# A change to a kernel

A Trainium2 kernel in Tile. Each change is traced through the code before it is run; then its result is given, and at the end why.

## The inputs

From the reference program:

~~~python
D_MODEL = 1024
BATCH = 1
SEQ = 1024
DEPTH = 2
N_A_LAYERS = DEPTH // 2
N_B_LAYERS = DEPTH - N_A_LAYERS
SSM_GROUP = 16
SSM_GROUPS = D_MODEL // SSM_GROUP
SSM_STATE = 64
DT_MIN = 0.001
DT_MAX = 0.1
HEAD_DIM = 64
HEADS_PER_GROUP = D_MODEL // HEAD_DIM
DILATED_GROUPS = ((128, 1), (512, 4), (2048, 16))
N_DIL = len(DILATED_GROUPS)
BAND = DILATED_GROUPS[0][0] // DILATED_GROUPS[0][1]
MAX_DIL = max(d for _, d in DILATED_GROUPS)
ATT_WIDTH = N_DIL * HEADS_PER_GROUP * HEAD_DIM
MERGED_WIDTH = HEADS_PER_GROUP * HEAD_DIM
NEG_BIG = -1e30
REL_BUCKETS = 32
REL_MAX_DIST = 2048
D_FF = 2816
CONV_WIDTH = 3
DN_ALPHA = (2.0 * DEPTH) ** 0.25
DN_BETA = (8.0 * DEPTH) ** -0.25
LN_EPS = 1e-5
kernel_name = 'yoco_s5_dilated_attn_deepnorm_trunk'
~~~

The reference program's inputs, by name, type and shape:

~~~text
x: float32 [1, 1024, 1024]
s5_lam_re: float32 [1, 64, 64]
s5_lam_im: float32 [1, 64, 64]
s5_log_dt: float32 [1, 64]
s5_b_re: float32 [1, 64, 64, 16]
s5_b_im: float32 [1, 64, 64, 16]
s5_c_re: float32 [1, 64, 16, 64]
s5_c_im: float32 [1, 64, 16, 64]
s5_d: float32 [1, 64, 16]
s5_w_glu: float32 [1, 1024, 1024]
s5_b_glu: float32 [1, 1024]
s5_w_out: float32 [1, 1024, 1024]
attn_w_kv: float32 [1024, 6144]
attn_w_q: float32 [1, 1024, 3072]
attn_w_out: float32 [1, 1024, 1024]
rel_bias: float32 [32, 48]
ffn_w_up: float32 [2, 1024, 5632]
ffn_conv_w: float32 [2, 3, 5632]
ffn_conv_b: float32 [2, 5632]
ffn_w_down: float32 [2, 2816, 1024]
ln_gain: float32 [2, 2, 1024]
ln_bias: float32 [2, 2, 1024]
~~~

## The kernel

This version passes the check below. Parts that the changes do not touch are left out, as marked.

~~~python
import math
from contextlib import ExitStack
import numpy as np
import concourse.bass as bass
import concourse.tile as tile
from concourse import mybir
from concourse.bass import ds, ts
F32 = mybir.dt.float32
F32R = mybir.dt.float32r
I32 = mybir.dt.int32
AF = mybir.ActivationFunctionType
ALU = mybir.AluOpType
# ... lines 13 to 15 left out
P = 128
D = 1024
T = 1024
# ... lines 19 to 23 left out
class Pool:
    def __init__(self, net, pool, bufs):
        self.net, self.pool, self.bufs = net, pool, bufs
    def tile(self, shape, dt, tag, name=None):
        bufs = self.bufs[tag] if tag in self.bufs else self.bufs["other"]
        return self.pool.tile(shape, dt, tag=tag, name=self.net.nm(name or tag), bufs=bufs)
class Net:
    def __init__(self, tc, ctx, a, out):
        self.tc, self.nc, self.a, self.out = tc, tc.nc, a, out
        self.ctx = ctx
        self.n = 0
    def pool(self, name, ctx=None, space=None, **bufs):
        kw = {} if space is None else {"space": space}
        p = (ctx or self.ctx).enter_context(self.tc.tile_pool(name=name, bufs=1, **kw))
        return Pool(self, p, bufs)
# ... lines 39 to 41 left out
    def persistent(self):
        nc, tc = self.nc, self.tc
        self.cp = self.pool("cp", other=1)
        self.ident = self.cp.tile([P, P], F32, "ident")
        self.lnT = self.cp.tile([P, 4, 2, KT], F32, "lnT")
        self.small = self.pool("small", other=3, fac=8)
# ... lines 48 to 50 left out
    def weight_pools(self, nw, nraw):
        self.rawp = self.pool("rawp", raw=nraw)
        self.wp = self.pool("wp", w=nw)
    def wload(self, src, pool=None, tag="w"):
        nc = self.nc
        pool = pool or self.wp
        raw = self.rawp.tile([P, D], F32, "raw", "raw")
        nc.sync.dma_start(raw[:], src)
        hi = pool.tile([P, D], F32R, tag, "wh")
        lo = pool.tile([P, D], F32R, tag, "wl")
        self.split(raw[:], hi[:], lo[:])
        return hi, lo
    def split(self, x, hi, lo, eng=None):
        nc = self.nc
        nc.scalar.copy(hi, x)
        (eng or nc.vector).tensor_tensor(out=lo, in0=x, in1=hi.bitcast(F32), op=ALU.subtract)
# ... lines 67 to 73 left out
    def type1(self, ps, w, xT, halves=(0, 1)):
# ... lines 75 to 81 left out
    def ln_stats(self, acc):
        nc, sp = self.nc, self.small
        st = sp.tile([P, 2, 6], F32, "st")
        for h in range(2):
            nc.vector.bn_stats(out=st[:, h, :], in_=acc[:, h * 512 : h * 512 + 512])
        mv = sp.tile([P, 2], F32, "mv")
        nc.vector.bn_aggr(out=mv[:], in_=st[:])
        v = sp.tile([P, 1], F32, "v")
        nc.vector.tensor_scalar(out=v[:], in0=mv[:, 1:2], scalar1=EPS, scalar2=None, op0=ALU.add)
        s = sp.tile([P, 1], F32, "s")
        nc.scalar.activation(s[:], v[:], AF.Sqrt)
        r = sp.tile([P, 1], F32, "r")
        nc.vector.reciprocal(r[:], s[:])
        t = sp.tile([P, 1], F32, "t")
        nc.vector.scalar_tensor_tensor(out=t[:], in0=r[:], scalar=r[:], in1=v[:], op0=ALU.mult, op1=ALU.mult)
        nc.vector.tensor_scalar(out=t[:], in0=t[:], scalar1=-0.5, scalar2=1.5, op0=ALU.mult, op1=ALU.add)
        r2 = sp.tile([P, 1], F32, "r2")
        nc.vector.tensor_tensor(out=r2[:], in0=r[:], in1=t[:], op=ALU.mult)
        return mv, r2
    def ln_apply(self, acc):
        mv, r = self.ln_stats(acc)
        self.nc.vector.tensor_scalar(
            out=acc[:], in0=acc[:], scalar1=mv[:, 0:1], scalar2=r[:], op0=ALU.subtract, op1=ALU.mult
        )
    def ln_affine(self, acc, gb, eng):
        eng.tensor_tensor(out=acc[:], in0=acc[:], in1=gb[0][:], op=ALU.mult)
        eng.tensor_tensor(out=acc[:], in0=acc[:], in1=gb[1][:], op=ALU.add)
    def ln_final(self, acc, gb, tt):
        nc = self.nc
        mv, r = self.ln_stats(acc)
        nc.vector.scalar_tensor_tensor(
            out=acc[:], in0=acc[:], scalar=mv[:, 0:1], in1=gb[0][:], op0=ALU.subtract, op1=ALU.mult
        )
        if tt < 6:
            nc.scalar.mul(acc[:], acc[:], r[:])
# ... lines 117 to 121 left out
    def load_gb(self, pool, i, tag="x"):
        r = []
        for j in range(2):
            t = pool.tile([P, D], F32, tag, "gb")
            self.nc.sync.dma_start(t[:], self.a["ln"][i, j : j + 1, :].broadcast_to([P, D]))
            r.append(t)
        return r
    def to_T(self, accs, hf, li, xp, tmp):
        nc = self.nc
        res = []
        for k in range(KT):
            ps = self.psp.tile([P, 512], F32, "tp")
# ... lines 134 to 136 left out
            if k % 2 == 0:
                two = tmp[0].tile([P, 2, 512], F32, tmp[1], "tmp")
# ... lines 139 to 147 left out
    def ffn(self, l, accs, hT, xp, wd_pool, first_half, after):
# ... lines 149 to 154 left out
        def start(ft, halves=(0, 1)):
            w = self.wload(a["w_up"][l, ft])
            ps = self.psp.tile([P, T], F32, "mm", "up")
            self.type1(ps, w, hT, halves)
            return w, ps
        def up(f):
# ... lines 161 to 182 left out
            hi = xp.tile([P, T], F32R, "x", "ah")
            lo = xp.tile([P, T], F32R, "x", "al")
            self.split(vf, hi[:], lo[:])
            return hi, lo
        def load_down(c, pool, tag):
            return [self.wload(a["w_down"][l, f], pool=pool, tag=tag) for f in c]
        def down(ws, aT, first, last):
            for tt in range(8):
                ps = self.psp.tile([P, D], F32, "mm", "dn")
                sl = slice(tt * P, tt * P + P)
                for i, (w, x) in enumerate(zip(ws, aT)):
                    ah, al = x[0][:, sl], x[1][:, sl]
                    for (l_, wi) in ((ah, 0), (ah, 1), (al, 0)):
                        for h in range(2):
                            nc.tensor.matmul(
                                ps[:, h * 512 : h * 512 + 512], l_, w[wi][:, h * 512 : h * 512 + 512],
                                start=(i == 0 and l_ is ah and wi == 0),
                                stop=(i == len(ws) - 1 and l_ is al),
# ... lines 201 to 214 left out
        for i in range(nch):
            c = list(range(i * CH, i * CH + CH))
            aT = [up(f) for f in c]
            if i == nch - 1:
                ws = load_down(prev[0], wd_pool, "wd") + load_down(c, self.xp, "x")
                down(ws, prev[1] + aT, first=False, last=True)
# ... lines 221 to 223 left out
NG = 3
LB = 384
def bias_onehot():
    oh = np.zeros((64, NG, LB), np.float32)
    for g, dil in enumerate((1, 4, 16)):
# ... lines 229 to 239 left out
def t5_bucket(dist):
# ... lines 241 to 243 left out
    dd = np.float32(max(dist, 1))
    large = exact + int(np.array(np.log(dd / exact) / math.log(2048 / exact) * (32 - exact)).astype(np.int64))
    return min(large, 31)
def attn_bias_rows(net, pool, ps1):
# ... lines 248 to 253 left out
    net.brow = net.dp.tile([NG, 16, LB], F32, name="brow")
    for g in range(NG):
        raw = pool.tile([P, 2, 512], F32, "s", "oh")
        nc.sync.dma_start(raw[0:64, 0, 0:LB], a["onehot"][:, g])
        ps = ps1.tile([P, 512], F32, "t", "bps")
        nc.tensor.matmul(ps[0:32, 0:LB], rb[:, g, :], raw[0:64, 0, 0:LB], start=True, stop=True)
        nc.scalar.copy(raw[0:16, 1, 0:LB], ps[0:16, 0:LB])
        nc.sync.dma_start(net.brow[g], raw[0:16, 1, 0:LB])
def attn_bias(net):
    net.bscr = []
    for g in range(NG):
        scr = net.dp.tile([16, P, LB], F32, name=f"bscr{g}")
        net.nc.gpsimd.dma_start(scr[:], net.brow[g].unsqueeze(1).broadcast_to([16, P, LB]))
        net.bscr.append(scr)
def skew(scr, h0, q0, qstep, nq):
    ap = scr[:]
    off = ap.offset + h0 * P * LB + q0 * (LB - 1) + 127
    return bass.AP(ap.tensor, off, [[qstep * (LB - 1), nq], [P * LB, 2], [1, 256]])
def tok_cols(xh, g, j):
    if g == 0:
        q = (j % 4) * P
        return slice(q, q + P)
    return slice(j // 2, 512, 4)
def tile_half(g, j):
    return j // 4 if g == 0 else j % 2
def value_tile(net, blk, j, hT, ws, ps, st):
    nc, g = net.nc, blk // 2
    hf = tile_half(g, j)
    for k in range(KT):
        x = hT[k][hf]
        cols = tok_cols(x, g, j)
        wh, wl = (w[:, (k % 2) * 512 : (k % 2) * 512 + 512] for w in ws[k // 2])
        net.mm3(ps, x[:, 0, cols], x[:, 1, cols], wh, wl, k == 0, k == KT - 1)
    (nc.scalar.copy if j % 2 else nc.vector.tensor_copy)(st.rearrange("p a b -> p (a b)"), ps)
    h0 = 4 * (blk % 2)
# ... lines 289 to 300 stand in the diff
    for blk in range(2 * NG):
# ... lines 302 to 308 stand in the diff
            value_tile(net, blk, j, hT, ws, ps[:], st[:])
    net.oscr = net.dp.tile([8, P, T], F32, name="oscr")
    nxt = Pair(net, 0, hT, ap)
    nxt.proj(0)
    for hp in range(8):
        pair = nxt
        for g in range(NG):
            if g:
                pair.proj(g)
            pair.scores(g)
        if hp < 7:
            nxt = Pair(net, hp + 1, hT, ap)
            nxt.proj(0)
        oT = pair.output()
    row = [[net.xp.tile([P, 2, 512], F32R, "x", "gT") for k in range(KT)] for _ in range(2)]
    for k in range(KT):
        if k < 7:
            raw = net.rawp.tile([P, T], F32, "raw", "oraw")
            nc.sync.dma_start(raw[:], net.oscr[k])
        else:
            raw = oT
        for hf in range(2):
            x = row[hf][k]
            net.split(raw[:, hf * 512 : hf * 512 + 512], x[:, 0, :], x[:, 1, :], nc.gpsimd if k < 7 else nc.vector)
    return [[row[hf][k] for hf in range(2)] for k in range(KT)]
def proj(net, w, hT, g, isq, ap):
    nc = net.nc
    wh = w[0][:].rearrange("p (k c) -> p k c", k=KT)
    wl = w[1][:].rearrange("p (k c) -> p k c", k=KT)
    X = [ap.tile([P, T], F32R, "q", "qs") for _ in range(2)]
    kl = None if isq else [ap.tile([P, T], F32R, "q", "kl") for _ in range(2)]
    for hf in range(2):
        sl = slice(hf * 512, hf * 512 + 512)
        ps = net.psA.tile([P, 512], F32, "mm", "qk")
# ... lines 343 to 369 stand in the diff
        nc = net.nc
        self.net, self.hp, self.hT, self.ap = net, hp, hT, ap
        self.qk = {}
        self.bt = ap.tile([P, NG, 2, 256], F32, "bt", "bt")
        for r in range(4):
            nc.sync.dma_start(self.bt[32 * r : 32 * r + 32, 0], skew(net.bscr[0], 2 * hp, r, 4, 32))
        for g in (1, 2):
            nc.sync.dma_start(self.bt[:, g], skew(net.bscr[g], 2 * hp, 0, 1, P))
    def proj(self, g):
        net, hp = self.net, self.hp
        self.qk[g] = [
# ... lines 381 to 387 stand in the diff
            self.st1 = sp.tile([P, 2, 2, 8], F32, "st1", "st1")
            self.st4 = sp.tile([P, 2, 2, 8], F32, "st4", "st4")
            self.mg = sp.tile([P, 2, 2, 8], F32, "mg", "mg")
        p1, p4, st1, mg = self.p1, self.p4, self.st1, self.mg
        q, k = self.qk[g]
        def ttr(out, s, b, m):
            nc.vector.tensor_tensor_reduce(
                out=out, in0=s, in1=b, scale=1.0, scalar=-3.0e38, op0=ALU.add, op1=ALU.max, accum_out=m
            )
        def smm(out, h, qs, ks):
            qx, kv = q[0][h], [k[0][h][:], k[1][h][:]]
            if isinstance(ks, int):
                kv = [x.rearrange("p (n r q) -> p n r q", n=2, r=4)[:, :, ks, :] for x in kv]
            else:
                kv = [x[:, ks] for x in kv]
            for i in range(2):
                nc.tensor.matmul(out, qx[:, qs], kv[i], start=(i == 0), stop=(i == 1))
        for h in range(2):
            if g == 0:
                for j in range(4):
                    ps = net.psS.tile([P, 512], F32, "s", "s")
                    for t in range(2):
                        n = 2 * j + t
                        lo = 128 if n == 0 else 0
                        o = ps[:, 256 * t + lo : 256 * t + 256]
                        smm(o, h, slice(n * P, n * P + P), slice((n - 1) * P + lo, n * P + P))
                    for t in range(2):
                        n = 2 * j + t
                        lo = 128 if n == 0 else 0
                        ttr(p1[h][:, n, lo:], ps[:, 256 * t + lo : 256 * t + 256], bt[:, 0, h, lo:], st1[:, h, 0, n : n + 1])
                nm = sp.tile([P, 8], F32, "nm1", "nm1")
                nc.vector.tensor_scalar(out=nm[:], in0=st1[:, h, 0], scalar1=-1.0, scalar2=None, op0=ALU.mult)
                for n in range(8):
                    x = p1[h][:, n, 128 if n == 0 else 0 :]
                    nc.scalar.activation(x, x, AF.Exp, bias=nm[:, n : n + 1], accum_out=st1[:, h, 1, n : n + 1])
            else:
                ps = net.psS.tile([P, 512], F32, "s", "s")
                for r in range(4):
                    sl = slice(r * P, r * P + P)
                    smm(ps[:, r * P : r * P + P], h, sl, sl)
                for r in range(4):
                    ttr(p4[h][:, r, (g - 1) * P : g * P], ps[:, r * P : r * P + P], bt[:, g, h, P:], mg[:, g - 1, h, 2 * r : 2 * r + 1])
                for j in range(2):
                    ps = net.psS.tile([P, 512], F32, "s", "s")
                    for t in range(2):
                        r = 2 * j + t
                        smm(ps[:, t * 256 : t * 256 + 256], h, slice(512 + r * P, 640 + r * P), r)
                    for t in range(2):
                        r = 2 * j + t
                        ttr(p4[h][:, r, g * 256 : g * 256 + 256], ps[:, t * 256 : t * 256 + 256], bt[:, g, h, :], mg[:, g - 1, h, 2 * r + 1 : 2 * r + 2])
# ... lines 438 to 444 stand in the diff
        for c, x in self.tiles4(h):
            nc.scalar.activation(x, x, AF.Exp, bias=nm[:, c : c + 1], accum_out=st4[:, 1, c : c + 1])
# ... lines 447 to 491 stand in the diff
        for g in range(NG):
# ... lines 493 to 506 stand in the diff
            for i, b in enumerate(blocks):
                nc.tensor.transpose(ps[:, i * P : i * P + P], b, net.ident[:])
            t = ap.tile([P, 512], F32, "pt", "pt")
            net.evn += 1
            (nc.scalar.copy if net.evn % 2 else nc.vector.tensor_copy)(t[:, :n], ps[:, :n])
            return t
        def pv(o, pieces):
            for v, oc, pt, st, sp_ in pieces:
                for h in range(2):
                    nc.tensor.matmul(
                        o[64 * h : 64 * h + 64, oc], v[:, 64 * h : 64 * h + 64], pt[h], start=st, stop=sp_
                    )
        o = net.psO.tile([P, T], F32, "o", "o")
        for b0, b1 in ((0, 2), (4, 6), (1, 3), (5, 7)):
            pt = []
            for h in range(2):
                bl = []
                for b in (b0, b1):
                    bl.append(p1[h][:, b, 128:256])
                    if b < 7:
                        bl.append(p1[h][:, b + 1, 0:128])
                pt.append(transposed(bl))
            for i, b in enumerate((b0, b1)):
                v = V[0][:, b, :]
                c = i * 256
                st, last = b in (0, 4), b in (3, 7)
                if b == 3:
                    pieces = [(v, slice(384, 512), [t[:, c : c + P] for t in pt], False, True),
                              (v, slice(512, 640), [t[:, c + P : c + 256] for t in pt], False, False)]
                else:
                    w = 128 if b == 7 else 256
                    pieces = [(v, slice(b * P, b * P + w), [t[:, c : c + w] for t in pt], st, last)]
                pv(o, pieces)
        oT = ap.tile([P, T], F32, "oT", "oT")
        nc.scalar.copy(
            oT[:].rearrange("p (n i r) -> p n r i", n=8, r=4), o[:].rearrange("p (n r i) -> p n r i", n=8, r=4)
        )
        o = net.psO.tile([P, T], F32, "o", "o")
        for j in range(2):
            for r in (2 * j, 2 * j + 1):
                pt = [transposed([p4[h][:, r, 0:128], p4[h][:, r, 256:384], p4[h][:, r, 128:256], p4[h][:, r, 512:640]]) for h in range(2)]
                for g in (1, 2):
                    pv(o, [(V[g][:, 2 * r, :], slice(r * 256, r * 256 + 256), [t[:, (g - 1) * 256 : g * 256] for t in pt],
                            g == 1 and r == 2 * j, False)])
            pt = [transposed([p4[h][:, r, g * 256 + 128 : g * 256 + 256] for r in (2 * j, 2 * j + 1) for g in (1, 2)]) for h in range(2)]
            for i, r in enumerate((2 * j, 2 * j + 1)):
                for g in (1, 2):
                    c = (2 * i + g - 1) * P
                    pv(o, [(V[g][:, 2 * r + 1, :], slice(r * 256 + 128, r * 256 + 256), [t[:, c : c + P] for t in pt],
                            False, i == 1 and g == 2)])
        nc.vector.tensor_tensor(
            out=oT[:].rearrange("p (n q r) -> p n q r", n=2, r=4),
            in0=oT[:].rearrange("p (n q r) -> p n q r", n=2, r=4),
            in1=o[:].rearrange("p (r n q) -> p n q r", r=4, n=2),
            op=ALU.add,
        )
        if self.hp < 7:
            nc.sync.dma_start(net.oscr[self.hp], oT[:])
        return oT
def setup(net, ctx):
    net.psA = net.pool("psA", ctx, PSUM, mm=2)
# ... lines 568 to 574 stand in the diff
CS = (4.166664568298827e-2, -1.388731625493765e-3, 2.443315711809948e-5)
def half_pi_parts():
    r, parts = math.pi / 2, []
    for _ in range(3):
        e = math.floor(math.log2(r)) - 7
        p = math.floor(r / 2.0**e) * 2.0**e
        parts.append(p)
        r -= p
    return parts + [r]
class S5:
    def __init__(self, net, sp, cs, psv, ps1):
        self.net, self.nc = net, net.nc
        self.sp, self.cs, self.psv, self.ps1 = sp, cs, psv, ps1
    def t(self, name="c", dt=F32):
        return self.cs.tile([P, 32], dt, "c32", name)
    def ts(self, x, s1, op0, s2=None, op1=None, e=None):
        o = self.t()
        (e or self.nc.vector).tensor_scalar(
            out=o[:], in0=x[:], scalar1=s1, scalar2=s2, op0=op0, **({"op1": op1} if op1 else {})
        )
        return o
    def tt(self, x, y, op, e=None):
        o = self.t()
        (e or self.nc.vector).tensor_tensor(out=o[:], in0=x[:], in1=y[:], op=op)
        return o
    def fma(self, x, s, y, e=None):
        if e is self.nc.gpsimd:
            return self.tt(self.ts(x, s, ALU.mult, e=e), y, ALU.add, e)
        o = self.t()
        self.nc.vector.scalar_tensor_tensor(out=o[:], in0=x[:], scalar=s, in1=y[:], op0=ALU.mult, op1=ALU.add)
        return o
    def rnd(self, x, s, b=0.0, e=None):
        if b:
            x, s = self.ts(x, s, ALU.mult, b, ALU.add, e), 1.0
        return self.ts(self.ts(x, s, ALU.mult, MAGIC, ALU.add, e), MAGIC, ALU.subtract, e=e)
# ... lines 610 to 620 left out
    def together(*gens):
        res, left = [None] * len(gens), list(enumerate(gens))
# ... lines 623 to 630 left out
    def g_exp(self, x):
        x = self.ts(x, -170.0, ALU.max, 170.0, ALU.min); yield
        k = self.ts(x, 1.0 / math.log(2.0), ALU.mult, MAGIC, ALU.add); yield
        k = self.ts(k, MAGIC, ALU.subtract); yield
# ... lines 635 to 637 left out
        k1 = self.ts(k1, MAGIC, ALU.subtract); yield
        p = self.ts(r, 1.0 / 5040, ALU.mult); yield
        k2 = self.tt(k, k1, ALU.subtract); yield
# ... lines 641 to 652 left out
    def g_sincos(self, th):
        q = self.ts(th, 2.0 / math.pi, ALU.mult, MAGIC, ALU.add); yield
        q = self.ts(q, MAGIC, ALU.subtract); yield
# ... lines 656 to 660 left out
        m = self.ts(m, MAGIC, ALU.subtract); yield
# ... lines 662 to 680 left out
        cn = self.tt(c1, s2, ALU.subtract); yield
        return self.tt(s1, c2, ALU.add), cn
    def g_den(self, lr, li):
# ... lines 684 to 687 left out
        self.nc.vector.reciprocal(rd[:], a[:])
        return rd
    def g_coeff(self, sn, cn, mag, lr, li, rd):
        m, a, sb = ALU.mult, ALU.add, ALU.subtract
# ... lines 692 to 696 left out
        x1 = self.tt(nr, lr, m); yield
        x4 = self.tt(nr, li, m); yield
        cr = self.tt(x1, x2, a); yield
        ci = self.tt(x3, x4, sb); yield
# ... lines 701 to 707 left out
    def load_params(self):
# ... lines 709 to 713 left out
        raw = self.s("braw")
        self.bb = [raw[:, i].rearrange("p (m c) -> p m c", c=16) for i in range(2)]
        self.cc = [cs.tile([P, 32, 16], F32, f"c{n}") for n in "ri"]
        for i, n in enumerate(("re", "im")):
# ... lines 718 to 721 left out
        self.eye = cs.tile([P, 16], F32, "eye")
        nc.sync.dma_start(self.eye[:], a["eye16"])
    def params(self):
        net, nc, cs = self.net, self.nc, self.cs
# ... lines 726 to 728 left out
        nc.scalar.mul(self.neg[:], net.ident[:], -1.0)
# ... lines 730 to 739 left out
        nc.gpsimd.tensor_tensor(
            out=self.de[:], in0=self.eye[:].unsqueeze(1).broadcast_to([P, 8, 16]),
            in1=self.dd[:].unsqueeze(2).broadcast_to([P, 8, 16]), op=ALU.mult,
# ... lines 743 to 749 left out
        self.tmp[e2] = [rt[:, i] for i in range(2)]
        x = cs.tile([P, 2, 32], F32, "rot0")
        nc.scalar.copy(x[:, 0], cn[:])
        nc.scalar.mul(x[:, 1], sn[:], -1.0)
# ... lines 754 to 759 left out
        for i, x in enumerate((cn, sn)):
# ... lines 761 to 763 left out
        nc.scalar.mul(self.npi[:], self.pw[:, 1], -1.0)
        self.raw, self.bb = self.bb, [cs.tile([P, 32, 16], F32, f"nb{n}") for n in "ri"]
        self.inputs(0, 8)
    def inputs(self, m0, m1):
        e, ms, sh = self.nc.vector, slice(m0, m1), [P, m1 - m0, 16]
        t = [x[:, : 16 * sh[1]].rearrange("p (m c) -> p m c", c=16) for x in self.big[0]]
        raw, nb = [x[:, ms] for x in self.raw], [x[:, ms] for x in self.bb]
        cb = [c[:, ms].unsqueeze(2).broadcast_to(sh) for c in self.co]
        e.tensor_tensor(out=t[0], in0=raw[0], in1=cb[0], op=ALU.mult)
        e.tensor_tensor(out=t[1], in0=raw[1], in1=cb[1], op=ALU.mult)
        e.tensor_tensor(out=nb[0], in0=t[0], in1=t[1], op=ALU.subtract)
        e.tensor_tensor(out=t[0], in0=raw[0], in1=cb[1], op=ALU.mult)
        e.tensor_tensor(out=t[1], in0=raw[1], in1=cb[0], op=ALU.mult)
        e.scalar_tensor_tensor(out=nb[1], in0=t[0], scalar=-1.0, in1=t[1], op0=ALU.mult, op1=ALU.subtract)
    def small_temps(self, shape, e):
        n = math.prod(shape)
        v = [x[:, : 2 * n].rearrange("p (a n) -> p a n", a=2) for x in self.tmp[e]]
        return [x.rearrange("p a (m k) -> p a m k", k=shape[-1]) for x in v] if len(shape) > 1 else v
    def powers(self, w, top, e):
        self.together(self.g_powers(w, top, e))
    def g_powers(self, w, top, e):
        n = 1
        while n <= top:
            t = self.small_temps((32, n), e)
            y = [w[:, i, :, n : n + 1].broadcast_to([P, 32, n]) for i in range(2)]
# ... lines 789 to 800 left out
    def g_cmul(self, o, x, y, t, eng, conj=False):
        e = eng.tensor_tensor
        sh = [P, 2] + list(x.shape[2:])
        yr, yi = ((y[:, 0], y[:, 1]) if not isinstance(y, list) else y)
        e(out=t[0], in0=x, in1=yr.unsqueeze(1).broadcast_to(sh), op=ALU.mult); yield
        e(out=t[1], in0=x, in1=yi.unsqueeze(1).broadcast_to(sh), op=ALU.mult); yield
        e(out=o[:, 0], in0=t[0][:, 0], in1=t[1][:, 1], op=ALU.add if conj else ALU.subtract); yield
        e(out=o[:, 1], in0=t[0][:, 1], in1=t[1][:, 0], op=ALU.subtract if conj else ALU.add); yield
    def g_cmulp(self, o, x, y, t, eng):
        e = eng.tensor_tensor
        e(out=t[0], in0=x[0], in1=y[0], op=ALU.mult); yield
        e(out=t[1], in0=x[1], in1=y[1], op=ALU.mult); yield
        e(out=o[0], in0=t[0], in1=t[1], op=ALU.subtract); yield
# ... lines 814 to 816 left out
    def s(self, name):
        return self.sp.tile([P, 2, 512], F32, "s", name)
# ... lines 819 to 821 left out
    def st_load(self, j):
        U = self.sp.tile([P, 1024], F32, "u", "U")
        self.nc.sync.dma_start(U[:], self.net.a["u"][:, j * 1024 : j * 1024 + 1024])
        self.S[j]["U"] = U
    def st_c0(self, j):
        S, ps_ = self.S[j], slice(4 * j, 4 * j + 4)
        S["W3"] = [self.sp.tile([P, 4, 9, 16], F32, "w3") for _ in range(2)]
        bz = self.bz[j % 2]
        for i in range(2):
            self.nc.scalar.copy(S["W3"][i][:, :, 0], self.cc[i][:, ps_, :])
            for g in range(2):
                s = slice(64 * g, 64 * g + 64)
                self.nc.scalar.copy(bz[s, i, :, g, :], self.bb[i][s, 4 * j : 4 * j + 4, :])
    def st_w3(self, j, eng):
        ps_ = slice(4 * j, 4 * j + 4)
        pk = [self.pw[:, i, ps_, 1:].unsqueeze(3).broadcast_to([P, 4, 8, 16]) for i in range(2)]
        ck = [w[:, ps_, :].unsqueeze(2).broadcast_to([P, 4, 8, 16]) for w in self.cc]
        t3 = self.big[0 if eng is self.nc.vector else 1]
        t3 = [t[:, :512].rearrange("p (m k c) -> p m k c", m=4, k=8) for t in t3]
        self.cmulp([w[:, :, 1:] for w in self.S[j]["W3"]], ck, pk, t3, eng)
    def st_ra(self, j, eng):
        S, ps_ = self.S[j], slice(4 * j, 4 * j + 4)
        S["R"] = R = self.s("R")
        rb = [self.rb[:, i, ps_, 0:8].unsqueeze(2).broadcast_to([P, 4, 8, 8]) for i in range(2)]
        ra = [self.ra[:, i, ps_, 0:8].unsqueeze(3).broadcast_to([P, 4, 8, 8]) for i in range(2)]
        t = self.big[0 if eng is self.nc.vector else 1]
        t = [x[:, :256].rearrange("p (m a b) -> p m a b", m=4, a=8) for x in t]
        o = [x[:, :, 0:8] for x in self.planes(R, "p (m a b) -> p m a b", m=4, a=16)]
        self.cmulp(o, rb, ra, t, eng)
    def st_rq(self, j):
        S = self.S[j]
        S["q"] = q = self.sp.tile([P, 2, 2, 4, 64], F32, "rq")
        r = S["R"][:].rearrange("p i (m a c) -> p i m a c", m=4, a=2)
        for m in range(4):
            for i in range(2):
                self.nc.scalar.mul(q[:, i, :, m], r[:, :, m, 0], self.ra[:, i, 4 * j + m, 8:9])
    def st_rb(self, j, eng):
        S, q = self.S[j], self.S[j]["q"]
        r = S["R"][:].rearrange("p i (m a c) -> p i m a c", m=4, a=2)
        eng.tensor_tensor(out=r[:, 0, :, 1], in0=q[:, 0, 0], in1=q[:, 1, 1], op=ALU.subtract)
        eng.tensor_tensor(out=r[:, 1, :, 1], in0=q[:, 0, 1], in1=q[:, 1, 0], op=ALU.add)
    def st_r8(self, j):
        nc, ps_ = self.nc, slice(4 * j, 4 * j + 4)
        r8 = self.sp.tile([P, 512], F32, "r8")
        r8v = r8[:].rearrange("p (m c) -> p m c", m=4)
        nc.gpsimd.memset(r8v[:, :, 0:1], 0.0)
        nc.scalar.copy(r8v[:, :, 1:], self.r8[:, ps_].unsqueeze(2).broadcast_to([P, 4, P - 1]))
        self.S[j]["r8"] = r8
    def st_wt(self, j):
        net, nc, ps_, S = self.net, self.nc, slice(4 * j, 4 * j + 4), self.S[j]
        pat, kw = "p (m s c) -> p m s c", dict(m=4, s=8)
        pk = [w.unsqueeze(3).broadcast_to([P, 4, 8, 16]) for w in (self.pw[:, 0, ps_, 0:8], self.npi[:, ps_, 0:8])]
        bk = [w[:, ps_, :].unsqueeze(2).broadcast_to([P, 4, 8, 16]) for w in self.bb]
# ... lines 875 to 881 left out
    def st_w1(self, j):
        net, nc, S = self.net, self.nc, self.S[j]
        x = S["wt"]
        W1 = self.s("W1")
        for i in range(2):
# ... lines 887 to 893 left out
            nc.scalar.copy(W1[:, i], ps[:])
        S["W1"] = W1
    def st_w2(self, j):
        nc, S = self.nc, self.S[j]
        ps = self.ps1.tile([P, 512], F32, "t", "mr")
# ... lines 899 to 905 left out
        ms = self.sp.tile([P, P], F32, "ms")
        nc.scalar.copy(ms[:], ps[:, 0:P])
        S["ms"] = ms
    def st_ms(self, j):
# ... lines 910 to 914 left out
        W2 = self.sp.tile([P, 8, P], F32, "w2")
# ... lines 916 to 920 left out
    def st_v(self, j):
        S = self.S[j]
        ps = self.psv.tile([P, 2, 512], F32, "v")
# ... lines 924 to 930 left out
    def st_scan(self, j):
        nc, S = self.nc, self.S[j]
        G, R = self.s("G"), S["R"]
        t = [x[:].rearrange("p (a n) -> p a n", a=2) for x in self.big[0]]
        self.cmul(G[:], S["v"][:], R[:], t, nc.vector, conj=True)
# ... lines 936 to 940 left out
        w = [x[:, :, 0:511] for x in (G[:], R[:], t[0], t[1])]
# ... lines 942 to 944 left out
    def st_y(self, j):
        nc, S = self.nc, self.S[j]
        Y = self.sp.tile([P, 1024], F32, "Y")
        ps = self.psv.tile([P, 2, 512], F32, "v", "y")
        for q in range(4):
# ... lines 950 to 954 left out
            for i in range(2):
                for h in range(2):
                    r = slice(64 * h, 64 * h + 64)
# ... lines 958 to 968 left out
    def st_t(self, j):
        net, nc, S = self.net, self.nc, self.S[j]
        S["o"] = [self.xp.tile([P, 2, 512], F32R, "x", "yT") for _ in range(2)]
        S["p"] = []
        for b in range(2):
# ... lines 974 to 978 left out
            for hf in range(2):
                hi, _, src = self.halves(S, b, hf)
                nc.scalar.copy(hi, src)
    def halves(self, S, b, hf):
        src = S["p"][b][:].rearrange("p (t c) -> p c t", t=4)[:, 64 * hf : 64 * hf + 64, :]
        x = S["o"][hf]
        hi, lo = (x[:, i, :].rearrange("p (c t) -> p c t", t=8)[:, :, 4 * b : 4 * b + 4] for i in range(2))
        return hi, lo, src
    def st_lo(self, j):
        S = self.S[j]
        for b in range(2):
            for hf in range(2):
                hi, lo, src = self.halves(S, b, hf)
                self.nc.vector.tensor_tensor(out=lo, in0=src, in1=hi.bitcast(F32), op=ALU.subtract)
    def run(self, xp, hT):
# ... lines 994 to 996 left out
        self.big = [[self.sp.tile([P, n], F32, f"tmp{e}{i}") for i in range(2)] for e, n in enumerate((1024, 512))]
        self.tmp = {nc.vector: [self.sp.tile([P, 1024], F32, "Y", "tmp2")[:] for _ in range(2)]}
# ... lines 999 to 1004 left out
    def emit(self):
        nc, pool = self.nc, self.nc.gpsimd
        zero = self.sp.tile([P, 8, P], F32, "w2", "zero")
# ... lines 1008 to 1059 left out
def glu(net, yT, pool, gp):
# ... lines 1061 to 1064 left out
    for f in range(KT):
        w = net.wload(a["w_glu"][f])
        ps = net.psp.tile([P, T], F32, "mm", "z")
# ... lines 1068 to 1072 left out
        for hf in range(2):
            sl = slice(hf * 512, hf * 512 + 512)
            y = yT[f][hf]
            nc.vector.tensor_tensor(out=t[:, sl], in0=y[:, 0, :].bitcast(F32), in1=y[:, 1, :].bitcast(F32), op=ALU.add)
            nc.vector.tensor_tensor(out=t[:, sl], in0=t[:, sl], in1=s[:, sl], op=ALU.mult)
            g = gp.tile([P, 2, 512], F32R, "y", "gT")
            net.split(t[:, sl], g[:, 0, :], g[:, 1, :])
# ... lines 1080 to 1082 left out
def out_proj(net, w, gT, load, accp, middle):
    nc = net.nc
    accs = []
    for tts in ((0, 1, 2), (3, 4, 5), (6, 7)):
# ... lines 1087 to 1089 left out
        pss = [net.psp.tile([P, D], F32, "mm", "wo") for _ in tts]
        for k in range(KT):
            wh, wl = net.wload(w[k])
            for tt, ps in zip(tts, pss):
                g, q = gT[k][tt // 4], tt % 4
                lh, ll = (g[:, i, q * P : q * P + P] for i in range(2))
                for h in range(2):
                    sl = slice(h * 512, h * 512 + 512)
                    net.mm3(ps[:, sl], lh, ll, wh[:, sl], wl[:, sl], k == 0, k == KT - 1)
        for tt, ps in zip(tts, pss):
            nc.vector.scalar_tensor_tensor(
                out=accs[tt][:], in0=accs[tt][:], scalar=ALPHA, in1=ps[:], op0=ALU.mult, op1=ALU.add
            )
            net.ln_apply(accs[tt])
        if 3 in tts:
            middle(accs)
    return accs
def program(tc, a, out):
    nc = tc.nc
    with ExitStack() as ctx:
        net = Net(tc, ctx, a, out)
        net.persistent()
        net.dp = ctx.enter_context(tc.tile_pool(name="dp", bufs=1, space=DRAM))
        xp = net.xp = net.pool("xp", x=16)
        yT = [[None, None] for _ in range(KT)]
        with ExitStack() as c:
            cs = net.pool("s5c", c, c32=31, other=1)
            sp = net.pool("s5", c, s=11, w3=8, w2=3, u=3, Y=2, ms=2, r8=2, rq=1, other=1)
            psv, ps1 = net.pool("psv", c, PSUM, v=2), net.pool("ps1", c, PSUM, t=4)
            s5 = S5(net, sp, cs, psv, ps1)
# ... lines 1120 to 1126 stand in the diff
                with ExitStack() as c:
                    gT = attention(net, hT, setup(net, c), V0)
            with ExitStack() as c:
                net.psp = net.pool(f"ps{l}", c, PSUM, mm=3, tp=2)
                accp = net.pool(f"acc{l}", c, acc=8)
                hT = [[None, None] for _ in range(KT)]
                def transposed(hf, li, tmp):
                    for k, t in enumerate(net.to_T(accs, hf, li, xp, tmp)):
                        hT[k][hf] = t
                with ExitStack() as c2:
                    gp = net.pool(f"g{l}", c2, y=16, sig=2)
                    def middle(accs):
                        for k, t in enumerate(net.to_T(accs, 0, 2 * l, xp, (gp, "sig"))):
                            hT[k][0] = t
                    if l == 0:
                        gT = glu(net, yT, gp, gp)
                        attn_bias(net)
                        def load(acc, tt):
                            nc.sync.dma_start(acc[:], a["x"][tt * P : tt * P + P, :])
                    else:
                        gb = net.load_gb(gp, 1, "y")
                        def load(acc, tt):
                            nc.sync.dma_start(acc[:], h1[tt * P : tt * P + P, :])
                            net.ln_affine(acc, gb, nc.gpsimd)
                    accs = out_proj(net, a["w_out0" if l == 0 else "w_out1"], gT, load, accp, middle)
                with ExitStack() as c2:
                    fp = net.pool(f"f{l}", c2, x=14, wd=4)
                    def first_half():
                        if True:
                            transposed(1, 2 * l, (fp, "x"))
# ... lines 1157 to 1175 left out
def feature_tiles(w):
    k, n = w.shape
    return w.reshape(k // P, P, n // P, P).transpose(2, 1, 0, 3).reshape(n // P, P, k)
def layout(i):
    g = lambda n: np.asarray(i[n])
    o = {}
    x = g("x")[0]
    o["x"] = x
    o["u"] = x.reshape(P, 8, 64, 16)[:, ::-1].transpose(1, 3, 2, 0).reshape(P, 64 * P)
    pl = lambda v: v.reshape(32, 2, 64).transpose(1, 2, 0).reshape(P, 32)
    o["lam_re"], o["lam_im"] = pl(g("s5_lam_re")[0]), pl(g("s5_lam_im")[0])
    o["log_dt"] = pl(np.broadcast_to(g("s5_log_dt")[0][:, None], (64, 64)))
    mat = lambda v: v.reshape(32, 2, 64, 16).transpose(1, 2, 0, 3).reshape(P, 32, 16)
    o["b_re"], o["b_im"] = mat(g("s5_b_re")[0]), mat(g("s5_b_im")[0])
    o["c_re"], o["c_im"] = (mat(g(n)[0].transpose(0, 2, 1)) for n in ("s5_c_re", "s5_c_im"))
    o["d_skip"] = g("s5_d")[0].reshape(8, P).T
    o["b_glu"] = g("s5_b_glu")[0].reshape(KT, P).T
    o["w_glu"] = feature_tiles(g("s5_w_glu")[0])
    o["w_out0"] = g("s5_w_out")[0].reshape(KT, P, D)
    o["w_out1"] = g("attn_w_out")[0].reshape(KT, P, D)
    kv = g("attn_w_kv")
    qk = lambda w: feature_tiles(w).reshape(NG, 8, P, D).transpose(1, 0, 2, 3)
    o["w_q"], o["w_k"] = qk(g("attn_w_q")[0]), qk(kv[:, : NG * D])
    o["w_v"] = kv[:, NG * D :].reshape(4, 2, P, 6, 512).transpose(3, 0, 2, 1, 4).reshape(6, 4, P, D)
    o["rel_bias"] = g("rel_bias")
    o["w_up"] = np.stack([feature_tiles(w) for w in g("ffn_w_up")])
    o["w_down"] = g("ffn_w_down").reshape(2, NF, P, D)
    cw = np.concatenate([g("ffn_conv_w"), g("ffn_conv_b")[:, None]], axis=1)
    o["convT"] = cw.reshape(2, 4, 2 * NF, P).transpose(0, 3, 1, 2)
    ln = np.stack([g("ln_gain").reshape(4, D), g("ln_bias").reshape(4, D)], axis=1)
    o["ln"] = ln
# ... lines 1207 to 1212 stand in the diff
    import concourse.bacc as bacc
    from concourse.bass_utils import run_bass_kernel_spmd
    arrays = layout(inputs)
    nc = bacc.Bacc("TRN2", target_bir_lowering=False, num_devices=1)
    a = {
        k: nc.dram_tensor(f"in_{k}", v.shape, mybir.dt.from_np(v.dtype), kind="ExternalInput").ap()
        for k, v in arrays.items()
    }
    out = nc.dram_tensor("out", (T, D), F32, kind="ExternalOutput").ap()
    with tile.TileContext(nc, schedule_with_timeline_sim=True) as tc:
        program(tc, a, out)
    r = run_bass_kernel_spmd(nc, [{f"in_{k}": v for k, v in arrays.items()}], core_ids=[0])
    return r.results[0]["out"].reshape(1, T, D)
~~~

## The check

Each version is built for the chip and then run in the instruction-level simulator with its race detector on. The run must end, and the outputs must be finite and agree with the reference within bounds. A version can fail by a data race, a semaphore race, a deadlock, NaN or inf, wrong values, a read of memory that it has not written, or a refusal by the build. The simulator fills memory that was never written with NaN and refuses most reads of bytes that still belong to an earlier tile. Tile gives a tile its slot at its first write; tiles of one tag take their slots in the order in which the code first writes them, while other ready work may be reordered; a deadlock over slots is found when the kernel is built.

## Change 1, to the kernel above

~~~diff
--- before.py
+++ after.py
@@ -289,12 +289,12 @@
     nc.sync.dma_start(net.vscr[g, h0 : h0 + 4, :, j, :].rearrange("h p c -> p h c"), st)
 def values_first(net, hT, pool):
     net.vscr = net.dp.tile([NG, 8, P, 8, P], F32, name="vscr")
-    ws = [net.wload(net.a["w_v"][0, i], **({"pool": pool, "tag": "x"} if i == 3 else {})) for i in range(4)]
+    ws = [net.wload(net.a["w_v"][0, i], **({"pool": pool, "tag": "x"} if i > 1 else {})) for i in range(4)]
     for j in range(4):
         ps = net.psp.tile([P, T], F32, "mm", "v0")
         st = pool.tile([P, 8, P], F32, "x", "vs")
         value_tile(net, 0, j, hT, ws, ps[:, 0:512], st[:, 0:4])
-    return ws[:3]
+    return ws[:2]
 def attention(net, hT, ap, ws):
     nc = net.nc
     net.evn = 0
@@ -302,7 +302,7 @@
         if blk:
             ws = [net.wload(net.a["w_v"][blk, i], **({"pool": ap, "tag": "q"} if i < 3 else {})) for i in range(4)]
         else:
-            ws = ws + [net.wload(net.a["w_v"][0, 3], pool=ap, tag="q")]
+            ws = ws + [net.wload(net.a["w_v"][0, i], pool=ap, tag="q") for i in (2, 3)]
         for j in range(8) if blk else range(4, 8):
             ps = net.psA.tile([P, 512], F32, "mm", "v")
             st = ap.tile([P, 4, P], F32, "pt", "vs")
@@ -343,27 +343,31 @@
         for k in range(KT):
             x = hT[k][hf]
             net.mm3(ps[:], wh[:, k, :], wl[:, k, :], x[:, 0, :], x[:, 1, :], k == 0, k == KT - 1)
-        tmp = ap.tile([P, 512], F32, "qt", "qt")
-        if g == 0:
-            o, i = tmp[:], ps[:]
-            if isq:
-                o = o.rearrange("p (n r i) -> p n r i", n=4, r=4)
-                i = i.rearrange("p (n i r) -> p n r i", n=4, r=4)
+        hi, lo = (ap.tile([P, 512], F32R, "qt", n) for n in ("qh", "ql"))
+        def view(t, src):
+            if g == 0 and not isq:
+                return t
+            if g == 0:
+                return t.rearrange("p (n i r) -> p n r i" if src else "p (n r i) -> p n r i", n=4, r=4)
+            return t.rearrange("p (q r) -> p r q" if src else "p (r q) -> p r q", r=4)
+        i, h_, l_ = view(ps[:], True), view(hi[:], False), view(lo[:], False)
+        if isq:
+            nc.scalar.copy(h_, i)
+            nc.vector.tensor_tensor(out=l_, in0=i, in1=h_.bitcast(F32), op=ALU.subtract)
         else:
-            o = tmp[:].rearrange("p (r q) -> p r q", r=4)
-            i = ps[:].rearrange("p (q r) -> p r q", r=4)
-        if isq:
-            nc.scalar.mul(o, i, 0.125)
-        else:
-            nc.scalar.copy(o, i)
+            nc.scalar.mul(h_, i, 0.125)
+            nc.vector.scalar_tensor_tensor(
+                out=l_, in0=i, scalar=0.125, in1=h_.bitcast(F32), op0=ALU.mult, op1=ALU.subtract
+            )
         for h in range(2):
-            r, o = slice(64 * h, 64 * h + 64), slice(64 - 64 * h, 128 - 64 * h)
-            hi = X[h][r, sl]
-            nc.scalar.copy(hi, tmp[r])
-            if not isq:
-                nc.scalar.copy(X[h][o, sl], tmp[r])
-            for lo in [X[h][o, sl]] if isq else [kl[h][r, sl], kl[h][o, sl]]:
-                nc.gpsimd.tensor_tensor(out=lo, in0=tmp[r], in1=hi.bitcast(F32), op=ALU.subtract)
+            r = slice(64 * h, 64 * h + 64)
+            for c in range(2):
+                o = slice(64 * c, 64 * c + 64)
+                if isq:
+                    nc.sync.dma_start(X[h][o, sl].bitcast(F32), (lo if c else hi)[r].bitcast(F32))
+                else:
+                    nc.sync.dma_start(X[h][o, sl].bitcast(F32), hi[r].bitcast(F32))
+                    nc.sync.dma_start(kl[h][o, sl].bitcast(F32), lo[r].bitcast(F32))
     return X, kl
 class Pair:
     def __init__(self, net, hp, hT, ap):
@@ -381,7 +385,7 @@
             proj(net, net.wload(net.a[w][hp, g]), self.hT, g, w == "w_q", self.ap) for w in ("w_q", "w_k")
         ]
     def scores(self, g):
-        net, nc, ap, sp, bt = self.net, self.net.nc, self.ap, self.net.small, self.bt
+        net, nc, ap, sp, bt = self.net, self.net.nc, self.ap, self.net.asp, self.bt
         if g == 0:
             self.p1 = [ap.tile([P, 8, 256], F32, "p1", "p1") for _ in range(2)]
             self.p4 = [ap.tile([P, 4, 768], F32, "p4", "p4") for _ in range(2)]
@@ -438,7 +442,7 @@
                 if g == 2 and self.hp == 7:
                     self.exps(h)
     def exps(self, h):
-        nc, sp, p4, st4 = self.net.nc, self.net.small, self.p4[h], self.st4[:, h]
+        nc, sp, p4, st4 = self.net.nc, self.net.asp, self.p4[h], self.st4[:, h]
         nm = sp.tile([P, 8], F32, "nm4", "nm4")
         nc.vector.tensor_tensor(out=st4[:, 0], in0=self.mg[:, 0, h], in1=self.mg[:, 1, h], op=ALU.max)
         nc.vector.tensor_scalar(out=nm[:], in0=st4[:, 0], scalar1=-1.0, scalar2=None, op0=ALU.mult)
@@ -447,45 +451,60 @@
     def tiles4(self, h):
         p4 = self.p4[h]
         return [(2 * r + n, p4[:, r, 256:768] if n else p4[:, r, 0:256]) for r in range(4) for n in range(2)]
-    def softmax(self, h):
-        nc, sp = self.net.nc, self.net.small
-        p1, st1, st4 = self.p1[h], self.st1[:, h], self.st4[:, h]
-        x1 = sp.tile([P, 2, 8], F32, "x1", "x1")
-        x4 = sp.tile([P, 2, 8], F32, "x4", "x4")
-        for aa in range(4):
-            for r in range(4):
-                A, R = slice(32 * aa, 32 * aa + 32), slice(32 * r, 32 * r + 32)
-                l1 = lambda t, s: t[s].rearrange("p s (n c) -> p s n c", c=4)[:, :, :, aa]
-                l4 = lambda t, s: t[s][:, :, 2 * r : 2 * r + 2]
-                nc.vector.tensor_copy(l4(x4, A), l1(st1, R))
-                nc.vector.tensor_copy(l1(x1, R), l4(st4, A))
-        f1, f4 = self.factor(st1, x1), self.factor(st4, x4)
-        for n in range(8):
-            x = p1[:, n, 128 if n == 0 else 0 :]
-            nc.vector.tensor_scalar(out=x, in0=x, scalar1=f1[:, n : n + 1], scalar2=None, op0=ALU.mult)
-        if self.hp < 7:
-            self.scale4(h, f4, nc.vector)
-        return f4
-    def scale4(self, h, f4, eng):
-        for c, x in self.tiles4(h):
-            eng.tensor_scalar(out=x, in0=x, scalar1=f4[:, c : c + 1], scalar2=None, op0=ALU.mult)
-    def factor(self, st, x):
-        nc = self.net.nc
-        f = lambda s: self.net.small.tile([P, 8], F32, "fac", s)
-        M = f("M")
-        nc.vector.tensor_tensor(out=M[:], in0=st[:, 0], in1=x[:, 0], op=ALU.max)
-        e, ex = f("e"), f("ex")
-        nc.vector.tensor_tensor(out=e[:], in0=st[:, 0], in1=M[:], op=ALU.subtract)
-        nc.vector.tensor_tensor(out=ex[:], in0=x[:, 0], in1=M[:], op=ALU.subtract)
+    def exchange(self, st, n, a, b):
+        net, nc = self.net, self.net.nc
+        bd = net.asp.tile([P, 4, 32], F32, "bd", "bd")
+        nc.vector.tensor_tensor(
+            out=bd[:, :, : 8 * n], in0=st.unsqueeze(1).broadcast_to([P, 4, 8 * n]),
+            in1=net.mask4[:].unsqueeze(2).broadcast_to([P, 4, 8 * n]), op=ALU.mult,
+        )
+        ps = net.psS.tile([P, 512], F32, "s", "x")
+        nc.tensor.matmul(
+            ps[:, : 32 * n], net.eye4[:], bd[:, :, : 8 * n], start=True, stop=True
+        )
+        return ps[:, : 32 * n].rearrange(f"p (c g {a} {b}) -> p g c {a} {b}", c=4, g=n, **({"r": 4} if a == "r" else {"a": 4}))
+    def softmax(self):
+        nc, sp = self.net.nc, self.net.asp
+        t = lambda shape, n: sp.tile([P] + shape, F32, n, n)
+        st1, st4 = self.st1, self.st4
+        x = t([2, 2, 8], "x1")
+        ps = self.exchange(st4[:].rearrange("p h s c -> p (h s c)"), 4, "r", "n")
+        for r in range(4):
+            R = slice(32 * r, 32 * r + 32)
+            nc.vector.tensor_copy(
+                x[R].rearrange("p h s (n a) -> p (h s) a n", a=4), ps[R, :, :, r, :]
+            )
+        M, e, y = t([2, 8], "M"), t([2, 2, 8], "e"), t([2, 2, 8], "y")
+        nc.vector.tensor_tensor(out=M[:], in0=st1[:, :, 0], in1=x[:, :, 0], op=ALU.max)
+        for i, s in enumerate((st1, x)):
+            nc.vector.tensor_tensor(out=e[:, i], in0=s[:, :, 0], in1=M[:], op=ALU.subtract)
         nc.scalar.activation(e[:], e[:], AF.Exp)
-        nc.scalar.activation(ex[:], ex[:], AF.Exp)
-        t = f("t")
-        nc.vector.tensor_tensor(out=t[:], in0=st[:, 1], in1=e[:], op=ALU.mult)
-        nc.vector.tensor_tensor(out=ex[:], in0=x[:, 1], in1=ex[:], op=ALU.mult)
-        nc.vector.tensor_tensor(out=t[:], in0=t[:], in1=ex[:], op=ALU.add)
-        nc.vector.reciprocal(t[:], t[:])
-        nc.vector.tensor_tensor(out=e[:], in0=e[:], in1=t[:], op=ALU.mult)
-        return e
+        for i, s in enumerate((st1, x)):
+            nc.vector.tensor_tensor(out=y[:, i], in0=s[:, :, 1], in1=e[:, i], op=ALU.mult)
+        nc.vector.tensor_tensor(out=M[:], in0=y[:, 0], in1=y[:, 1], op=ALU.add)
+        nc.vector.reciprocal(M[:], M[:])
+        f4 = t([2, 8], "f4")
+        g = t([2, 8], "g4")
+        nc.vector.tensor_tensor(out=g[:], in0=e[:, 1], in1=M[:], op=ALU.mult)
+        ps = self.exchange(g[:].rearrange("p h c -> p (h c)"), 2, "n", "a")
+        f1 = t([2, 8], "f1")
+        nc.vector.tensor_tensor(out=f1[:], in0=e[:, 0], in1=M[:], op=ALU.mult)
+        for a in range(4):
+            A = slice(32 * a, 32 * a + 32)
+            nc.vector.tensor_copy(
+                f4[A].rearrange("p h (r n) -> p h r n", r=4), ps[A, :, :, :, a]
+            )
+        for h in range(2):
+            for n in range(8):
+                p = self.p1[h][:, n, 128 if n == 0 else 0 :]
+                nc.vector.tensor_scalar(out=p, in0=p, scalar1=f1[:, h, n : n + 1], scalar2=None, op0=ALU.mult)
+        for c in range(8):
+            for h in range(2):
+                p = self.tiles4(h)[c][1]
+                if h:
+                    nc.scalar.mul(p, p, f4[:, h, c : c + 1])
+                else:
+                    nc.vector.tensor_scalar(out=p, in0=p, scalar1=f4[:, h, c : c + 1], scalar2=None, op0=ALU.mult)
     def output(self):
         net, nc, ap, p1, p4 = self.net, self.net.nc, self.ap, self.p1, self.p4
         V = []
@@ -493,14 +512,10 @@
             v = ap.tile([P, 8, P], F32, "V", "V")
             nc.sync.dma_start(v[:], net.vscr[g, self.hp])
             V.append(v)
-        for h in range(2):
-            if self.hp < 7:
+        if self.hp < 7:
+            for h in range(2):
                 self.exps(h)
-            f4 = self.softmax(h)
-            if self.hp == 7 and h == 0:
-                self.scale4(h, f4, nc.gpsimd)
-        if self.hp == 7:
-            self.scale4(1, f4, nc.vector)
+        self.softmax()
         def transposed(blocks):
             n = len(blocks) * P
             ps = net.psT.tile([P, 512], F32, "s", "t")
@@ -568,7 +583,12 @@
     net.psS = net.pool("psS", ctx, PSUM, s=4)
     net.psT = net.psS
     net.psO = net.pool("psO", ctx, PSUM, o=1)
-    return net.pool("ap", ctx, q=9, qt=2, V=2, oT=1, p1=2, p4=2, bt=1, pt=4)
+    net.asp = net.pool("asp", ctx, eye4=1, mask4=1, bd=1, x1=1, y=1, g4=1, other=2)
+    net.eye4 = net.asp.tile([P, P], F32, "eye4")
+    net.mask4 = net.asp.tile([P, 4], F32, "mask4")
+    net.nc.sync.dma_start(net.eye4[:], net.a["eye4"])
+    net.nc.sync.dma_start(net.mask4[:], net.a["mask4"])
+    return net.pool("ap", ctx, q=10, qt=4, V=2, oT=1, p1=2, p4=2, bt=1, pt=4)
 MAGIC = 12582912.0
 LN2_HI, LN2_LO = 0.693359375, -2.12194440e-4
 SN = (-1.6666654611e-1, 8.3321608736e-3, -1.9515295891e-4)
@@ -1120,7 +1140,7 @@
             s5.load_params()
             attn_bias_rows(net, sp, ps1)
             s5.run(xp, yT)
-        net.weight_pools(6, 2)
+        net.weight_pools(4, 2)
         h1 = net.dp.tile([T, D], F32, name="h1")
         for l in range(2):
             if l == 1:
@@ -1207,6 +1227,8 @@
     o["lnT"] = ln.reshape(4, 2, KT, P).transpose(3, 0, 1, 2)
     o["ident"] = np.eye(P, dtype=np.float32)
     o["eye16"] = np.tile(np.eye(16, dtype=np.float32), (8, 1))
+    o["eye4"] = np.tile(np.eye(32, dtype=np.float32), (4, 4))
+    o["mask4"] = np.repeat(np.eye(4, dtype=np.float32), 32, axis=0)
     o["onehot"] = bias_onehot()
     return {k: np.ascontiguousarray(v) for k, v in o.items()}
 def kernel(**inputs):
~~~

### Trace

1. Hunks in order.
- `values_first`: weights i=2,3 go to tag "x" of `pool`; returns `ws[:2]`.
- `attention`: block 0 reloads i=2,3 into tag "q".
- `proj`: `tmp` becomes two F32R "qt" tiles `hi`, `lo`, split straight from PSUM; 0.125 moves from q to k; SBUF-to-SBUF DMAs on `nc.sync` fill `X` and `kl`.
- `scores`, `exps`: small tiles move to the pool `asp`.
- `softmax`: both heads at once; `exchange` uses `bd`, `mask4`, `eye4` and one matmul into psS tag "s".
- `output`: `exps` for both heads, then one `softmax()`.
- `setup`: new pool `asp`, loads of `eye4`, `mask4`; q 9→10, qt 2→4.
- `weight_pools`: tag "w" 6→4.
- `layout`: `eye4`, `mask4`.

2. Tag "w" with four slots: can a write wait on a release that lies behind it? Each `wload` takes two tiles.
- `values_first` puts i=0,1 in "w": 4 tiles, live through block 0 of `attention`. No other "w" load is printed in between, since block 0 uses "q".
- Blocks 1 to 5 put only i=3 in "w": 2 tiles, after block 0's readers.
- `Pair.proj`, `glu`, `out_proj` and `start` load one pair and read it in the matmuls that follow.
- `start` returns `w` to `up`, whose body is left out, as is the caller of `values_first`. Tag "x" of its pool now holds 4 weight tiles plus `st`; in `fp` (x=14) this fits.
The printed lines never hold more than 4 "w" tiles.

3. Tag "q", ten slots. Block 0 holds 4 tiles, blocks 1 to 5 hold 6. Block 1 makes 4+6=10; block 2's loads wait on matmuls that come earlier in program order. In `proj`, q takes 2 tiles and k takes 4, so 6 per group. `proj(g+1)` takes the 4 free slots, then waits for group g's tiles, whose last readers are the `smm` matmuls of `scores(g)`, written earlier. First writes: `kl[0]` is now written before `X[1]`, all inside one call; the waiting DMA depends only on earlier code. Tag "qt": 2 per half, 4 slots, released by those DMAs. No cycle forms.

4. Values in `proj`. For q, c=0 rows 0:64 receive `hi[r]` and c=1 rows 64:128 receive `lo[r]`. For k, both halves of `X[h]` receive `hi[r]` and both halves of `kl[h]` receive `lo[r]`. `smm` contracts over 128 rows: qh·kh+ql·kh, then qh·kl+ql·kl. The full product appears for h=0 and h=1, and all 128 rows of both `sl` halves are written. Scaling by 0.125 is exact, and `l_` = 0.125·ps − hi. The views equal the old `o` and `i` patterns. The vector op has one PSUM input, `i`, and one SBUF input, which is what the Trainium skill, "PSUM — Partial Sum Buffer", allows; it also calls any two engines on one bank a collision, and here the vector read depends on `h_`, so it follows the scalar read.

5. Are the DMAs legal? The Trainium skill, "DMA: Bandwidth & Descriptors", says a float32r destination always casts and casts are GpSimd-only. Both sides carry `.bitcast(F32)`, so these are plain float32 copies with 512 contiguous elements over 64 partitions. The matmul then reads `X` as F32R, with bits already rounded by the writes to `hi` and `lo`. Whether a build check wants the last writer of an F32R operand to have that dtype, the Trainium skill does not say; this stays open as a refusal risk.

6. Slots in `asp`. With other=2: `st1`, `st4`, `mg` are one tile per pair. The next pair's `st1` and `mg` are first written in its `scores` and its `st4` in its `exps`, after `output` of this pair. `nm1` and `nm4` rotate two per use. `bd=1`: the first `bd` is released by the first matmul, and the second is written after it. `x1`, `y`, `g4` have one slot and one tile per pair, read within the same `softmax`. psS: two more tiles, each released by four vector copies. `eye4 =` and `mask4 =` are loaded in `setup` before any `exchange`.

7. First exchange, n=4. `st4` flattens to 32 columns (h s c), c=2r+n. `bd[p,c,:]` = st4[p,:]·mask4[p,c], with mask4[p,c]=1 for p//32=c; all 4×32 elements are written. `eye4[p,m]`=1 where p≡m mod 32, so `ps[m,c,j]` = st4[32c+m%32, j], 128 columns, one bank, `start=True`. The view is (c g r n) = 4·4·4·2 = 128. For partitions R, `ps[R,:,:,r,:]` is [g, c, n]; the destination is "(h s) a n" with column 4n+a. So x[32r+i, 4n+a] = st4[32a+i, 2r+n]. The removed line `tensor_copy(l1(x1, R), l4(st4, A))` made the same mapping. Check with r=1, i=0, a=2, n=1: x column 6 is tile 6, token 768+4·0+1=769; st4 row 64, column 3, is token 512+4·64+1=769. They match. r=0..3 cover all 128 partitions, three free dims each.

8. Do unwritten or infinite values enter the mask product? `st4[:,0]` is written by `exps` for all 8 columns and `st4[:,1]` by `accum_out`; for hp=7 `scores` calls `exps(h)` at g=2, otherwise `output` does. Maxima start from −3.0e38 and are finite, so the product with 0 is 0 and each sum has one non-zero term. Both matmul operands are F32. A rounding in the exchanged maximum would shift the factor relative to the `nm` used in the exponent; how exact an F32 matmul is, the Trainium skill does not say, and with one term times 1.0 only operand rounding could enter.

9. The factors. `e` is indexed [i, h, col], `s[:, :, 0]` is [h, col]. M = max, e0 = exp(m1−M), e1 = exp(m4−M), total = s1·e0 + s4·e1, f1 = e0/total, g = e1/total. One of e0, e1 is 1 and its sum is at least 1, so the reciprocal is finite. g is the old `factor(st4, x4)` held in the layout of `p1`.

10. Second exchange, n=2. `bd[:, :, :16]` is written and only that slice is read, a [128,4,16] moving operand with step 32, output `ps[:, :64]`. The view is (c g n a) = 4·2·2·4 = 64, with c now the source quadrant r. `ps[A,:,:,:,a]` is [h, r, n], and the destination "h (r n)". So f4[32a+i, h, 2r+n] = g[32r+i, h, 4n+a], the inverse of step 7: a=2, r=1, n=1 returns column 6 to column 3. `tiles4(h)[c]` has c=2r+n in list order. The scaling of `p4[1]` by `nc.scalar.mul` uses a [128,1] F32 scale, and `p4[0]` is a separate tile on the vector engine; Tile orders both against the transposes. The removed GpSimd ops carried no hand-written waits.

11. Space per partition. "w" gives back 8 KiB. "q" adds 4 KiB, "qt" goes from 2×2 to 4×2 KiB, adding 4 KiB. `asp` holds eye4 512 B, bd 512 B and about 2.5 KiB in total, while `small` loses those tags and `fac`. The net change is near zero; the full total cannot be formed.

12. Weighing. No printed line leads to a certain fault. Open risks: a refusal over the bitcast DMA into F32R tiles or a tight SBUF, and a slot cycle on "w" inside the unseen `up`. The riskiest new access is the PSUM read `ps[A, :, :, :, a]`; the matmul into `ps[:, : 32 * n]` writes exactly the 64 columns it views. The forecast is a pass.

Verdict before the run: it passes the check (chance of passing: 66 in 100).

### Result

The version passed the check. It also gave the right result on a Trainium2 chip.

## Why change 1 passed

A near version deadlocked:

~~~text
DeadlockException: Deadlock detected!
Tile wh_1055_7491 (needed by I-7493, InstTensorCopy from kernel.py::65) is waiting for a slot of tag 'w' of pool 'wp' (bufs=4); all of that tag's slots are held by wh_1049_7479, wh_1052_7485, wl_1050_7480, wl_1053_7486.
Tile v0_1066_7585 (needed by I-7587, InstMatmult from kernel.py::69) is waiting for a slot of tag 'mm' of pool 'ps0' (bufs=3); all of that tag's slots are held by v0_1060_7501, v0_1062_7529, v0_1064_7557.
Tile raw_1101_7829 (needed by I-7830, InstDMACopy from kernel.py::58) is waiting for a slot of tag 'raw' of pool 'rawp' (bufs=2); all of that tag's slots are held by raw_1054_7489, raw_1090_7711.
[cut]
~~~

From that version to this one:

~~~diff
--- before.py
+++ after.py
@@ -290,10 +290,10 @@
 def values_first(net, hT, pool):
     net.vscr = net.dp.tile([NG, 8, P, 8, P], F32, name="vscr")
-    ws = [net.wload(net.a["w_v"][0, i], **({"pool": pool, "tag": "x"} if i == 3 else {})) for i in range(4)]
+    ws = [net.wload(net.a["w_v"][0, i], **({"pool": pool, "tag": "x"} if i > 1 else {})) for i in range(4)]
     for j in range(4):
         ps = net.psp.tile([P, T], F32, "mm", "v0")
         st = pool.tile([P, 8, P], F32, "x", "vs")
         value_tile(net, 0, j, hT, ws, ps[:, 0:512], st[:, 0:4])
-    return ws[:3]
+    return ws[:2]
 def attention(net, hT, ap, ws):
     nc = net.nc
@@ -303,5 +303,5 @@
             ws = [net.wload(net.a["w_v"][blk, i], **({"pool": ap, "tag": "q"} if i < 3 else {})) for i in range(4)]
         else:
-            ws = ws + [net.wload(net.a["w_v"][0, 3], pool=ap, tag="q")]
+            ws = ws + [net.wload(net.a["w_v"][0, i], pool=ap, tag="q") for i in (2, 3)]
         for j in range(8) if blk else range(4, 8):
             ps = net.psA.tile([P, 512], F32, "mm", "v")
~~~

The easiest place to break was tag "w" after `net.weight_pools(4, 2)`. Each `wload` takes two tiles, `wh` and `wl`. `value_tile` reads `ws[k // 2]` for every j, so all four weight pairs stay live through j = 0 to 3, and those returned stay live through block 0 of `attention`.

The near version kept `if i == 3`, which puts i = 0, 1, 2 in "w": six tiles for four slots. The message matches that count. `wh_1055_7491` waits while `wh_1049_7479`, `wl_1050_7480`, `wh_1052_7485` and `wl_1053_7486` hold every slot; these are likely pair 2 and pairs 0 and 1. Pairs 0 and 1 are released only after matmuls of later j. The fourth group, `v0_1066_7585`, also reads pairs 0 and 1 and waits for a slot of "mm" (bufs=3), so the cycle closes through that tag. The three `v0` groups that hold the "mm" slots cannot finish without pair 2. The wait on "raw" likely follows: `raw_1054_7489` is held by the blocked `wh` write. The same lines were safe in the passing kernel because `weight_pools(6, 2)` gave six slots.

The rule comes from the code and the message: tiles of one tag that are live together must fit its `bufs`. `if i > 1` leaves exactly four tiles in "w". `ws[:2]` with `for i in (2, 3)` reloads the other two pairs into "q".

The trace in hindsight. Step 2 decided it: i = 0, 1 give four "w" tiles for four slots. Step 3 misleads in "`kl[0]` is now written before `X[1]`": the order holds but is not new, since the removed loop over h also wrote `kl[0]` at h = 0, ahead of `X[1]`. Step 2 rested on left-out lines (`up`, the caller of `values_first`), and "in `fp` (x=14) this fits" guessed the pool. Step 11's 2.5 KiB is low: the printed tags of `asp` sum to 2896 B, about 2.8 KiB, before slot padding. The build and the chip run settle the bitcast DMAs, the SBUF total, the "w" cycle in `up`, and, within the check's bounds, the F32 exchange matmul.

To carry over. When a change lowers the `bufs` of a tag, count at every allocation site the tiles of that tag that one loop needs live together, two per `wload` here, including those returned to a later function. The count must not exceed the new `bufs` where the release of the tiles that hold the slots depends on the tile that waits.
